# A change to a kernel

A Trainium2 kernel in Tile for eight cores. Each change is traced through the code before it is run; then its result is given, and at the end why.

## The inputs

From the reference program:

~~~python
D_MODEL = 1024
BATCH = 1
SEQ = 512
DEPTH = 2
HEAD_DIM = 64
MIX_WIDTH = D_MODEL
ATT_Q_HEADS = (MIX_WIDTH // 2) // HEAD_DIM
ATT_KV_HEADS = 2
ATT_GROUP = ATT_Q_HEADS // ATT_KV_HEADS
ATT_WIDTH = ATT_Q_HEADS * HEAD_DIM
ATT_KV_WIDTH = ATT_KV_HEADS * HEAD_DIM
WINDOW = 128
BLOCK = 128
RWKV_HEADS = (MIX_WIDTH // 4) // HEAD_DIM
RWKV_WIDTH = RWKV_HEADS * HEAD_DIM
DECAY_LORA = 64
ICLR_LORA = 64
GATE_LORA = 128
RWKV_GN_EPS = 64e-5
CONV_WIDTH = MIX_WIDTH - ATT_WIDTH - RWKV_WIDTH
CONV_K = 3
ATT_PROJ_WIDTH = ATT_WIDTH + 2 * ATT_KV_WIDTH
RWKV_SIZES = (RWKV_WIDTH, RWKV_WIDTH, RWKV_WIDTH, DECAY_LORA, ICLR_LORA, GATE_LORA)
RWKV_PROJ_WIDTH = 3 * RWKV_WIDTH + DECAY_LORA + ICLR_LORA + GATE_LORA
CONV_PROJ_WIDTH = 3 * CONV_WIDTH
PROJ_WIDTH = ATT_PROJ_WIDTH + RWKV_PROJ_WIDTH + CONV_PROJ_WIDTH
D_FF = 2816
N_MOD = 9
EPS = 1e-6
kernel_name = "hymba_style_hybrid_swa_rwkv7_shortconv_macaron_adaln"
_drawn_inputs = setup_float32
def setup_float32(seed: int = 0) -> dict:
    key = jax.random.key(0)
    ks = iter(jax.random.split(key, 32))
    nrm = lambda shape, s: jax.random.normal(next(ks), shape, jnp.float32) * s
    L, D = DEPTH, D_MODEL
    return {
        'x': nrm((BATCH, SEQ, D), 1.0),
        'c': nrm((BATCH, D), 1.0),
        'w_ada': nrm((L, D, N_MOD * D), 0.1 * D ** -0.5),
        'b_ada': nrm((L, N_MOD * D), 0.01),
        'g_ffn1': 1.0 + nrm((L, D), 0.05),
        'w_ffn1_in': nrm((L, D, 2 * D_FF), D ** -0.5),
        'w_ffn1_out': nrm((L, D_FF, D), D_FF ** -0.5),
        'g_mix': 1.0 + nrm((L, D), 0.05),
        'w_mix_in': nrm((L, D, PROJ_WIDTH), D ** -0.5),
        'w_mix_out': nrm((L, MIX_WIDTH, D), MIX_WIDTH ** -0.5),
        'att_q_gain': 1.0 + nrm((L, HEAD_DIM), 0.05),
        'att_k_gain': 1.0 + nrm((L, HEAD_DIM), 0.05),
        'att_sinks': nrm((L, ATT_Q_HEADS), 1.0),
        'rwkv_mu': jax.random.uniform(next(ks), (L, RWKV_PROJ_WIDTH), jnp.float32),
        'rwkv_w0': jax.random.uniform(next(ks), (L, RWKV_WIDTH), jnp.float32, -6.0, -1.0),
        'rwkv_w_w2': nrm((L, DECAY_LORA, RWKV_WIDTH), 0.1 * DECAY_LORA ** -0.5),
        'rwkv_a0': nrm((L, RWKV_WIDTH), 0.1),
        'rwkv_a_w2': nrm((L, ICLR_LORA, RWKV_WIDTH), 0.1 * ICLR_LORA ** -0.5),
        'rwkv_g_w2': nrm((L, GATE_LORA, RWKV_WIDTH), GATE_LORA ** -0.5),
        'rwkv_k_k': 1.0 + nrm((L, RWKV_WIDTH), 0.1),
        'rwkv_k_a': 1.0 + nrm((L, RWKV_WIDTH), 0.1),
        'rwkv_r_k': nrm((L, RWKV_HEADS, HEAD_DIM), 0.1),
        'rwkv_gn_w': 1.0 + nrm((L, RWKV_WIDTH), 0.05),
        'rwkv_gn_b': nrm((L, RWKV_WIDTH), 0.01),
        'conv_w': nrm((L, CONV_K, CONV_WIDTH), CONV_K ** -0.5),
        'g_ffn2': 1.0 + nrm((L, D), 0.05),
        'w_ffn2_in': nrm((L, D, 2 * D_FF), D ** -0.5),
        'w_ffn2_out': nrm((L, D_FF, D), D_FF ** -0.5),
    }
def setup_float32(seed=0):
    import zlib
    import numpy as np
    out = dict(_drawn_inputs(seed))
    spreads = {}
    factors = {'att_q_gain': 6.777,
     'att_k_gain': 7.327,
     'att_sinks': 12.419,
     'rwkv_w_w2': 8.0,
     'rwkv_a0': 3.526,
     'rwkv_a_w2': 3.645,
     'rwkv_gn_w': 3.338,
     'rwkv_gn_b': 8.0}
    for name, (base, spread) in spreads.items():
        noise = np.random.default_rng([zlib.crc32(name.encode()), seed]).standard_normal(out[name].shape)
        drawn = base * np.exp(spread * noise) if base else spread * noise
        out[name] = __import__('jax').numpy.asarray(drawn.astype(out[name].dtype))
    for name, factor in factors.items():
        out[name] = (out[name] * factor).astype(out[name].dtype)
    return out
def setup_inputs():
    return {k: jnp.asarray(v).astype(jnp.bfloat16) for k, v in setup_float32(0).items()}
~~~

## The kernel

This version passes the check below.

~~~python
from concourse import mybir
import concourse.bass as bass
from concourse.masks import make_identity
BF = mybir.dt.bfloat16
F32 = mybir.dt.float32
FH = mybir.dt.float16
I32 = mybir.dt.int32
ALU = mybir.AluOpType
AF = mybir.ActivationFunctionType
EPS = 1e-6
GN_EPS = 64e-5
NEG = -1e30
E05 = 0.6065306597126334
RSK, RS1, RS0 = 7.091169937227611, -3.334380736793054, 4.997306299611438
NP = 4
TOK = 512 // NP
OWN = TOK // 8
WB = 2
def input_shard_spec():
    return {}
def kernel(tc, ins, outs):
    nc = tc.nc
    V, S, T, Pl = nc.vector, nc.scalar, nc.tensor, nc.gpsimd
    r = nc.sync.partition_id()
    ra = nc.scalar.partition_id()
    head = r // 2
    kvh = r // 4
    oth = r + 1 - 2 * (r % 2)
    ds = bass.ds
    SYNC = mybir.DependencyInfo(mybir.DependencyClass.Sync, mybir.DependencyReason.DATA)
    hist = []
    small = []
    limit = [800000]
    def load(dst, src, nbytes, after=None):
        if not nbytes and after is None:
            nc.scalar.dma_start(dst, src)
            return
        i = nc.sync.dma_start(dst, src)
        for q in small[:2]:
            nc.sync.dma_start(*q)
        del small[:2]
        if after:
            tc.add_manual_dep(i.ins, after.ins.name, SYNC, reason="window")
        tot = 0
        for (j, b) in reversed(hist):
            tot += b
            if tot >= limit[0]:
                tc.add_manual_dep(i.ins, j.ins.name, SYNC, reason="pace")
                break
        hist.append((i, nbytes))
    import contextlib
    st = contextlib.ExitStack()
    with st, tc.block(name="body", schedule_with_timeline_sim=True):
        wp = st.enter_context(tc.sbuf_pool(name="wts", bufs=1))
        wp2 = st.enter_context(tc.sbuf_pool(name="wts2", bufs=2))
        cp = st.enter_context(tc.sbuf_pool(name="consts", bufs=1))
        wk = st.enter_context(tc.sbuf_pool(name="work", bufs=WB))
        ps2 = st.enter_context(tc.psum_pool(name="ps2", bufs=2))
        ps1 = st.enter_context(tc.psum_pool(name="ps1", bufs=1))
        def bank(tag, dt=F32, n=512):
            return (ps1 if tag in ("mm", "at") else ps2).tile([128, n], dt, name=tag)
        def wv(name, l):
            return ins[name][l].rearrange("(kt p) c -> p kt c", p=128)
        fin, fout, wmi, wmo = {}, {}, {}, {}
        def load_ffn_in(l, f, after=None):
            fin[l, f] = wp2.tile([128, 8, 704], BF, name="fin")
            wi = wv(f"w_ffn{f}_in", l)
            for k in range(2):
                for g in range(2):
                    load(fin[l, f][:, 4 * k:4 * k + 4, g * 352:(g + 1) * 352], wi[:, 4 * k:4 * k + 4, ds(r * 352 + g * 2816, 352)], 360448, after)
        def load_ffn_out(l, f, after=None):
            w = ins[f"w_ffn{f}_out"]
            fout[l, f] = wp2.tile([128, 3, 1024], BF, name="fout")
            for a in range(2):
                load(fout[l, f][:, a, :], w[l, ds(r * 352 + 128 * a, 128), :], 262144, after)
            Pl.memset(fout[l, f][0:32, 2, :], 0.0)
            load(fout[l, f][32:128, 2, :], w[l, ds(r * 352 + 256, 96), :], 196608, after)
        def load_mix(l, after=None):
            w = wmi[l] = wp.tile([128, 8, 736], BF, name=f"wmi{l}")
            s = wv("w_mix_in", l)
            def piece(dst, n, off):
                load(w[:, :, dst:dst + n], s[:, :, off if isinstance(off, slice) else ds(off, n)], 2048 * n * (2 if n < 256 else 1), after)
            piece(128, 64, head * 64 + 1024)
            piece(192, 64, head * 64 + 768)
            piece(256, 256, slice(1536, 1792))
            piece(512, 64, kvh * 64 + 640)
            piece(576, 32, r * 32 + 1280)
            piece(608, 32, oth * 32 + 1280)
            piece(0, 64, r * 64)
            piece(64, 64, kvh * 64 + 512)
            piece(640, 32, r * 32 + 1792)
            piece(672, 32, r * 32 + 2048)
            piece(704, 32, r * 32 + 2304)
            o = wmo[l] = wp.tile([128, 1024], BF, name=f"wmo{l}")
            load(o[0:64, :], ins["w_mix_out"][l, ds(r * 64, 64), :], 131072, after)
            load(o[64:96, :], ins["w_mix_out"][l, ds(r * 32 + 512, 32), :], 65536, after)
            load(o[96:128, :], ins["w_mix_out"][l, ds(r * 32 + 768, 32), :], 65536, after)
        vrow1 = cp.tile([128, 128], BF, name="vrow1")
        vrow2 = cp.tile([72, 128], BF, name="vrow2")
        vrow3 = cp.tile([32, 128], BF, name="vrow3")
        Pl.memset(vrow3[:], 0.0)
        kp = lambda ap: ap.rearrange("l (k p) -> (l k) p", p=128)
        warm = cp.tile([128, 1], F32, name="warm")
        V.memset(warm[:], 0.0)
        S.activation(warm[:], warm[:], AF.Tanh)
        crow = cp.tile([8, 128], BF, name="crow")
        nc.sync.dma_start(crow[:], kp(ins["c"][:, :]))
        wada = [wp.tile([128, 8, 1152], BF, name="wada")]
        for k in range(2):
            load(wada[0][:, 4 * k:4 * k + 4, 0:384], wv("w_ada", 0)[:, 4 * k:4 * k + 4, ds(r * 384, 384)], 393216)
        xo = wk.tile([128, 1024], BF, name="ho")
        for p in range(NP):
            load(xo[p * OWN:(p + 1) * OWN, :], ins["x"][0, ds(ra * OWN + p * TOK, OWN), :], 0)
        small.append((vrow1[0:8, :], kp(ins["c"][:, :])))
        small.append((vrow1[8:24, :], kp(ins["g_ffn1"][:, :])))
        small.append((vrow1[56:128, :], kp(ins["b_ada"][0:1, :])))
        small.append((vrow1[24:40, :], kp(ins["g_mix"][:, :])))
        small.append((vrow1[40:56, :], kp(ins["g_ffn2"][:, :])))
        mu = ins["rwkv_mu"]
        small.append((vrow3[0:2, 0:64], mu[:, ds(head * 64 + 256, 64)]))
        small.append((vrow3[0:2, 64:128], mu[:, ds(head * 64, 64)]))
        small.append((vrow3[2:4, :], mu[:, 768:896]))
        small.append((vrow3[4:6, :], mu[:, 896:1024]))
        small.append((vrow3[6:8, 64:96], mu[:, ds(r * 32 + 512, 32)]))
        small.append((vrow3[6:8, 96:128], mu[:, ds(oth * 32 + 512, 32)]))
        small.append((vrow3[8:10, 0:64], ins["rwkv_w0"][:, ds(head * 64, 64)]))
        small.append((vrow3[8:10, 64:128], ins["rwkv_a0"][:, ds(head * 64, 64)]))
        small.append((vrow3[10:12, 0:64], ins["rwkv_k_k"][:, ds(head * 64, 64)]))
        small.append((vrow3[12:14, 0:64], ins["rwkv_k_a"][:, ds(head * 64, 64)]))
        small.append((vrow3[14:16, 0:64], ins["rwkv_r_k"].rearrange("l h d -> l (h d)")[:, ds(head * 64, 64)]))
        small.append((vrow3[16:18, 0:32], ins["rwkv_gn_w"][:, ds(r * 32, 32)]))
        small.append((vrow3[18:20, 0:32], ins["rwkv_gn_b"][:, ds(r * 32, 32)]))
        small.append((vrow3[20:26, 0:32], ins["conv_w"].rearrange("l k c -> (l k) c")[:, ds(r * 32, 32)]))
        small.append((vrow3[26:28, 0:64], ins["att_q_gain"][:, :]))
        small.append((vrow3[28:30, 0:64], ins["att_k_gain"][:, :]))
        sinkb = cp.tile([128, 2], BF, name="sinkb")
        small.append((sinkb[:], ins["att_sinks"][:, ds(r, 1)].rearrange("l o -> o l").to_broadcast([128, 2])))
        w3 = cp.tile([128, 2, 128], BF, name="w3")
        V.memset(w3[:], 0.0)
        small.append((w3[0:64, :, 0:64], ins["rwkv_w_w2"].rearrange("l k c -> k l c")[:, :, ds(head * 64, 64)]))
        small.append((w3[64:128, :, 64:128], ins["rwkv_a_w2"].rearrange("l k c -> k l c")[:, :, ds(head * 64, 64)]))
        wg2 = cp.tile([128, 2, 32], BF, name="wg2")
        small.append((wg2[:], ins["rwkv_g_w2"].rearrange("l k c -> k l c")[:, :, ds(r * 32, 32)]))
        load_ffn_in(0, 1)
        load_ffn_out(0, 1)
        for k in range(4):
            load(wada[0][:, 2 * k:2 * k + 2, 384:1152], wv("w_ada", 0)[:, 2 * k:2 * k + 2, ds(r * 768 + 3072, 768)], 393216)
        load_mix(0)
        def load_later(after):
            load(vrow2[:], kp(ins["b_ada"][1:2, :]), 0, after)
            load_ffn_in(0, 2, after)
            load_ffn_out(0, 2, after)
            wada.append(wp.tile([128, 8, 1152], BF, name="wada"))
            for q in range(4):
                load(wada[1][:, 2 * q:2 * q + 2, :], wv("w_ada", 1)[:, 2 * q:2 * q + 2, ds(r * 1152, 1152)], 589824, after)
            load_ffn_in(1, 1, after)
            load_ffn_out(1, 1, after)
            load_mix(1, after)
        ident = cp.tile([128, 128], BF, name="ident")
        make_identity(nc, ident[:])
        identh = cp.tile([128, 128], FH, name="identh")
        V.tensor_copy(identh[:], ident[:])
        identf = cp.tile([128, 128], F32, name="identf")
        V.tensor_copy(identf[:], ident[:])
        nident = cp.tile([64, 64], BF, name="nident")
        V.tensor_scalar(nident[:], ident[0:64, 0:64], -1.0, None, op0=ALU.mult)
        onesD = cp.tile([128, 128], BF, name="onesD")
        V.memset(onesD[:], 1.0 / 1024.0)
        ones1 = cp.tile([128, 64], BF, name="ones1")
        V.memset(ones1[:], 1.0)
        onesf = cp.tile([128, 128], F32, name="onesf")
        V.memset(onesf[:], 1.0)
        blk2 = cp.tile([128, 2], BF, name="blk2")
        V.memset(blk2[:], 0.0)
        V.memset(blk2[0:64, 0:1], 1.0 / 64.0)
        V.memset(blk2[64:128, 1:2], 1.0 / 64.0)
        zcol = cp.tile([128, 4], F32, name="zcol")
        V.memset(zcol[:], 0.0)
        maskS = cp.tile([128, 256], BF, name="maskS")
        Pl.memset(maskS[:], 0.0)
        Pl.affine_select(out=maskS[:, 0:128], in_=maskS[:, 0:128], pattern=[[1, 128]], compare_op=ALU.is_gt,
                         fill=NEG, base=0, channel_multiplier=-1)
        Pl.affine_select(out=maskS[:, 128:256], in_=maskS[:, 128:256], pattern=[[-1, 128]], compare_op=ALU.is_ge,
                         fill=NEG, base=0, channel_multiplier=1)
        maskA = cp.tile([128, 256], F32, name="maskA")
        Pl.memset(maskA[:, 0:128], -1.0)
        Pl.memset(maskA[:, 128:256], 1.0)
        Pl.affine_select(out=maskA[:, 0:128], in_=maskA[:, 0:128], pattern=[[1, 128]], compare_op=ALU.is_gt,
                         fill=0.0, base=0, channel_multiplier=-1)
        Pl.affine_select(out=maskA[:, 128:256], in_=maskA[:, 128:256], pattern=[[1, 128]], compare_op=ALU.is_ge,
                         fill=0.0, base=0, channel_multiplier=-1)
        Pl.memset(maskA[0:64, 64:128], 0.0)
        Pl.memset(maskA[0:64, 192:256], 0.0)
        scm = cp.tile([64, 256], F32, name="scm")
        V.memset(scm[:], 1.0)
        for q in range(4):
            V.memset(scm[:, 64 * q:64 * q + 1], 0.0)
        bk2 = [cp.tile([128, 2, 2, 128], FH, name=f"bk2_{p}") for p in range(2)]
        for p in range(2):
            Pl.memset(bk2[p][:], 0.0)
        eps65 = cp.tile([64, 2, 4, 65], F32, name="eP65")
        V.memset(eps65[:], 1.0)
        mhalf = cp.tile([128, 1], F32, name="mhalf")
        V.memset(mhalf[:], -0.5)
        def rsqrt(x, shape, nm):
            sl = (slice(0, shape[0]),) + tuple(slice(0, s) for s in shape[1:])
            y = wk.tile([128] + shape[1:], F32, name=f"rsy_{nm}")[sl]
            t = wk.tile([128] + shape[1:], F32, name=f"rst_{nm}")[sl]
            if nm in ('g0', 'g1'):
                Pl.tensor_tensor(y, x, mhalf[sl[0]].to_broadcast(shape), op=ALU.pow)
                return y
            ti = wk.tile([128] + shape[1:], I32, name=f"rsi_{nm}")[sl]
            V.tensor_scalar(ti, x.bitcast(I32), 1, None, op0=ALU.arith_shift_right)
            V.tensor_scalar(y.bitcast(I32), ti, -1.0, 1597463007.0, op0=ALU.mult, op1=ALU.add)
            V.tensor_tensor(t, y, y, op=ALU.mult)
            V.tensor_tensor(t, t, x, op=ALU.mult)
            V.scalar_tensor_tensor(t, t, RS1, t, op0=ALU.add, op1=ALU.mult)
            V.scalar_tensor_tensor(y, t, RS0, y, op0=ALU.add, op1=ALU.mult)
            return y
        cT = cp.tile([128, 8], BF, name="cT")
        cth = cp.tile([128, 8], F32, name="cth")
        pcr = bank("at", BF, 1024)
        T.transpose(pcr[:, 0:8], crow[:], ident[0:8, 0:8])
        ccol = cp.tile([128, 8], F32, name="ccol")
        V.tensor_copy(ccol[:], pcr[:, 0:8])
        S.activation(cth[:], ccol[:], AF.Tanh, scale=0.5)
        V.scalar_tensor_tensor(cth[:], cth[:], 1.0, ccol[:], op0=ALU.add, op1=ALU.mult)
        V.tensor_scalar(cT[:], cth[:], 0.5, None, op0=ALU.mult)
        hres = [cp.tile([128, 8, OWN], F32, name=f"hres{p}") for p in range(NP)]
        px = bank("pj", BF, 1024)
        for kt in range(8):
            T.transpose(px[:, kt * 64:(kt + 1) * 64], xo[0:64, kt * 128:(kt + 1) * 128], ident[0:64, 0:64])
        xT = cp.tile([128, 8, 64], F32, name="xT")
        V.tensor_copy(xT[:].rearrange("p a b -> p (a b)"), px[:, 0:512])
        agb = [cp.tile([128, 8, 8, OWN], FH, name=f"agb{p}") for p in range(NP)]
        rsb = [cp.tile([128, 8, TOK], FH, name=f"rsb{p}") for p in range(NP)]
        snd = [cp.tile([128, 8, 8, OWN], FH, name=f"snd{p}") for p in range(NP)]
        hnb = [cp.tile([128, TOK], FH, name=f"hnb{p}") for p in range(NP)]
        mb = [cp.tile([128, 8, n], F32, name=f"mb{i}") for i, n in enumerate((3, 6, 9))]
        NS = 13 * NP + 3
        cc = st.enter_context(tc.collective(
            replica_groups=[list(range(8))],
            shared_outs=[t[:] for t in (*agb, *rsb, *mb)], sems=NS))
        sems = list(cc.sems)
        def gather(dst, src, pat="R p f -> S p R f"):
            s = sems.pop(0)
            n = cc.remote_dma_broadcast_einops(dst, src, remote_sem=s, repeat=pat)
            cc.wait_inc(s, n, acquire=[dst])
        def a2a(p):
            s = sems.pop(0)
            n = cc.remote_dma_broadcast_einops(rsb[p][:], snd[p][:].rearrange("p s a b -> p s (a b)"), remote_sem=s,
                                               rearrange="R p S f -> S p R f")
            cc.wait_inc(s, n, acquire=[rsb[p][:]])
        def ag(p):
            gather(agb[p][:].rearrange("p r a b -> p r (a b)"), hnb[p][:])
        def mod_part(l, c0, n, i):
            ps = bank("at")
            for j in range(n):
                for k in range(8):
                    T.matmul(ps[:, j:j + 1], wada[l][:, k, c0 + j * 128:c0 + (j + 1) * 128], cT[:, k:k + 1],
                             start=(k == 0), stop=(k == 7))
            ms = cp.tile([128, n], F32, name=f"ms{i}")
            V.tensor_copy(ms[:], ps[:, 0:n])
            gather(mb[i][:], ms[:])
        mods = {}
        def mod_cols(l, kind, m, sc, g):
            o = cp.tile([128, 8], F32, name=f"mod{l}_{m}")
            i, base = (2, 0) if l else ((0, 0) if m < 3 else (1, 24))
            src = mb[i][:].rearrange("p a b -> p (a b)")[:, m * 8 - base:m * 8 - base + 8]
            b = vT1[:, 56 + m * 8:64 + m * 8] if l == 0 else vT2[:, m * 8:m * 8 + 8]
            V.tensor_tensor(o[:], src, b, op=ALU.add)
            if kind == 1:
                V.scalar_tensor_tensor(o[:], o[:], 1.0, g, op0=ALU.add, op1=ALU.mult)
            if kind == 2:
                V.tensor_scalar(o[:], o[:], sc, sc, op0=ALU.mult, op1=ALU.add)
            mods[l, m] = o
        def mod_ready(l, ms):
            for m in ms:
                f = m // 3
                g = vT1[:, 8 + 16 * f + 8 * l:16 + 16 * f + 8 * l]
                mod_cols(l, m % 3, m, 1.0 if f == 1 else 0.25, g)
        def norm(p, l, f):
            G, Sh = mods[l, 3 * f + 1], mods[l, 3 * f]
            h = hres[p]
            sq = wk.tile([128, 8, OWN], BF, name="nsq")
            S.activation(sq[:], h[:], AF.Square)
            hg = wk.tile([128, 8, OWN], F32, name="nhg")
            V.tensor_tensor(hg[:], h[:], G[:].unsqueeze(2).to_broadcast([128, 8, OWN]), op=ALU.mult)
            ps = bank("mm")
            for kt in range(8):
                T.matmul(ps[:, 0:OWN], onesD[:], sq[:, kt, :], start=(kt == 0), stop=(kt == 7))
            x = wk.tile([128, OWN], F32, name="nx")
            V.tensor_scalar(x[:], ps[:, 0:OWN], EPS, RSK, op0=ALU.add, op1=ALU.mult)
            y = rsqrt(x[:], [128, OWN], "n")
            V.tensor_tensor(hg[:], hg[:], y.unsqueeze(1).to_broadcast([128, 8, OWN]), op=ALU.mult)
            V.tensor_tensor(hnb[p][:].rearrange("p (a b) -> p a b", b=OWN), hg[:],
                            Sh[:].unsqueeze(2).to_broadcast([128, 8, OWN]), op=ALU.add)
        def red(p, gate):
            ps = bank("mm")
            for R in range(8):
                T.matmul(ps[:, 0:TOK], ident[:], rsb[p][:, R, :], start=(R == 0), stop=(R == 7))
            t = wk.tile([128, 8, OWN], F32, name="redt")
            V.tensor_tensor(t[:], ps[:, 0:TOK].rearrange("p (a b) -> p a b", b=OWN),
                            gate[:].unsqueeze(2).to_broadcast([128, 8, OWN]), op=ALU.mult)
            V.tensor_tensor(hres[p][:], hres[p][:], t[:], op=ALU.add)
        def out_proj(p, mms, tag, split=False):
            for h in range(2):
                ps = bank(tag)
                for j in range(4):
                    kt = 4 * h + j
                    for i, (w, a) in enumerate(mms):
                        T.matmul(ps[:, j * TOK:(j + 1) * TOK], w[:, kt * 128:(kt + 1) * 128], a, start=(i == 0), stop=(i == len(mms) - 1))
                dst = snd[p][:, :, 4 * h:4 * h + 4, :].rearrange("p s k t -> p k s t")
                src = ps[:].rearrange("p (k s t) -> p k s t", s=8, t=OWN)
                if split and h:
                    V.tensor_copy(dst, src)
                else:
                    S.activation(dst, src, AF.Copy)
            a2a(p)
        def ffn(p, l, f, middle=None):
            wi, wo = fin[l, f], fout[l, f]
            tag = "rw1" if p % 2 and (f, p) != (2, 1) else "pj"
            pgu = [bank(tag), bank(tag)]
            for g in range(2):
                for m in range(3):
                    lo = g * 352 + (m * 128 if m < 2 else 224)
                    for kt in range(8):
                        last = T.matmul(pgu[g][:, m * TOK:(m + 1) * TOK].rearrange("p (s t) -> p s t", t=OWN),
                                        wi[:, kt, lo:lo + 128], agb[p][:, :, kt, :], start=(kt == 0), stop=(kt == 7))
            th = wk.tile([128, 3 * TOK], F32, name="fth")
            act = wk.tile([128, 3 * TOK], FH, name="fact")
            S.activation(th[:], pgu[0][:, 0:3 * TOK], AF.Tanh, scale=0.5)
            V.scalar_tensor_tensor(th[:], th[:], 1.0, pgu[0][:, 0:3 * TOK], op0=ALU.add, op1=ALU.mult)
            V.tensor_tensor(act[:], th[:], pgu[1][:, 0:3 * TOK], op=ALU.mult)
            if middle:
                middle(last)
            out_proj(p, [(wo[:, m, :], act[:, m * TOK:(m + 1) * TOK]) for m in range(3)], "rw0", split=(l == 1 and f == 2 and p == 3))
        carry, outs_mix, mixes, pins = {}, {}, {}, {}
        NOSYNC = mybir.DependencyInfo(mybir.DependencyClass.NoSync, mybir.DependencyReason.DATA)
        def mix(P, l, window=None):
            w = wmi[l]
            rw = f"rw{P}"
            c0 = 256 * P
            blk = lambda t, b: t[:, 128 * b:128 * b + 128]
            def proj(ps, p, lo, n):
                for kt in range(8):
                    o = T.matmul(ps[0:n].rearrange("p (s t) -> p s t", t=OWN), w[:, kt, lo:lo + n],
                                 agb[p][:, :, kt, :], start=(kt == 0), stop=(kt == 7))
                return o
            for b in range(2):
                pA = bank("pj")
                for i in (1, 0, 3, 2):
                    o = proj(pA[:, i * 128:(i + 1) * 128], 2 * P + b, (128, 256, 384, 512)[i], 128)
                S.activation(raw[:, :, 1 + c0 + 128 * b:129 + c0 + 128 * b], pA[:].rearrange("p (a t) -> p a t", t=128), AF.Copy)
            if window:
                window(o)
            m1 = bank("pj")
            m2 = bank("pj")
            for i, d in ((1, m1[:, 256:512]), (0, m1[:, 0:256]), (2, m2[:, 0:256])):
                T.matmul(d, dmu[:, l, i, 0, :], raw[:, i, 1 + c0:257 + c0], start=True, stop=False)
                T.matmul(d, dmu[:, l, i, 1, :], raw[:, i, c0:256 + c0], start=False, stop=True)
            for b in range(2):
                d, t0 = m2[:, 256 + 128 * b:384 + 128 * b], c0 + 128 * b
                T.matmul(d, raw[:, 3, 1 + t0:129 + t0], dmu[:, l, 3, 0, :], start=True, stop=False)
                T.matmul(d, raw[:, 3, t0:128 + t0], dmu[:, l, 3, 1, :], start=False, stop=True)
            P3 = wk.tile([128, 256], FH, name="P3")
            S.activation(P3[0:64, :], m1[0:64, 256:512], AF.Tanh)
            S.activation(P3[64:128, :], m1[64:128, 256:512], AF.Copy)
            kkc = vT3[0:64, 10 + l:11 + l]
            ps3 = bank(rw)
            T.matmul(ps3[:, 0:256], w3[:, l, :], P3[:], start=True, stop=True)
            th3 = wk.tile([128, 256], F32, name="th3")
            S.activation(th3[:], ps3[:, 0:256], AF.Tanh, scale=0.5, bias=hwa[:, l:l + 1])
            P2 = wk.tile([64, 2, 256], FH, name="P2")
            S.activation(P2[:, 0, :], m1[0:64, 0:256], AF.Copy)
            S.activation(P2[:, 1, :], m1[64:128, 0:256], AF.Copy)
            kr_, rr_ = P2[:, 0, :], P2[:, 1, :]
            sqk = wk.tile([64, 256], BF, name="sqk")
            S.activation(sqk[:], kr_, AF.Square, scale=kkc)
            for b in range(2):
                T.matmul(ps3[:, 256 + b:257 + b], blk(sqk, b), ones1[0:64, 0:1], start=True, stop=True)
            lw = wk.tile([64, 256], F32, name="lw")
            V.tensor_scalar(lw[:], th3[0:64, :], -0.5 * E05, -0.5 * E05, op0=ALU.mult, op1=ALU.add)
            cum = wk.tile([64, 256], F32, name="cum")
            V.tensor_tensor_scan(cum[:], scm[:], lw[:], 0.0, ALU.mult, ALU.add)
            ch = lambda t: t.rearrange("p (c t) -> p c t", t=64)
            eP = eps65[:, P]
            iP = wk.tile([64, 256], F32, name="iP")
            S.activation(iP[:], cum[:], AF.Exp, scale=-1.0)
            S.activation(eP[:, :, 1:65], ch(cum[:]), AF.Exp)
            ka = wk.tile([64, 2, 256], FH, name="ka")
            V.tensor_scalar(ka[:, 0, :], th3[64:128, :], hkk[:, l:l + 1], hkk[:, l:l + 1], op0=ALU.mult, op1=ALU.add)
            V.tensor_scalar(ka[:, 1, :], th3[64:128, :], hka[:, l:l + 1], oka[:, l:l + 1], op0=ALU.mult, op1=ALU.add)
            V.tensor_tensor(ka[:], ka[:], kr_.unsqueeze(1).to_broadcast([64, 2, 256]), op=ALU.mult)
            k2 = ka[:, 1, :]
            d2 = wk.tile([128, 2], F32, name="d2")
            V.tensor_scalar(d2[:], ps3[:, 256:258], 1e-24, None, op0=ALU.max)
            V.reciprocal(d2[:], d2[:])
            vtok = wk.tile([128, 2, 128], FH, name="vtok")
            S.activation(vtok[:].rearrange("p b c -> p (b c)"), m2[:, 256:512], AF.Copy)
            P4 = wk.tile([128, 256], FH, name="P4")
            S.activation(P4[:], m2[:, 0:256], AF.Tanh, scale=0.5)
            KR = wk.tile([64, 2, 256], BF, name="KR")
            BbKb = wk.tile([64, 2, 256], BF, name="BbKb")
            V.tensor_tensor(BbKb[:, 0, :], ka[:, 0, :], iP[:], op=ALU.mult)
            V.scalar_tensor_tensor(ch(KR[:, 0, :]), ch(kr_), kkc, eP[:, :, 0:64], op0=ALU.mult, op1=ALU.mult)
            V.tensor_tensor(BbKb[:, 1, :], ka[:, 1, :], iP[:], op=ALU.mult)
            psA = bank(rw)
            for a in range(2):
                for b in range(2):
                    T.matmul(psA[:, (2 * a + b) * 128:(2 * a + b + 1) * 128], blk(BbKb[:, a, :], b), blk(KR[:, 0, :], b),
                             start=True, stop=True)
            MS = wk.tile([128, 2, 2, 128], FH, name="MS")
            for b in range(2):
                V.scalar_tensor_tensor(MS[:, 0, b, :], psA[:, 128 * b:128 * b + 128], d2[:, b:b + 1], maskA[:, 0:128],
                                       op0=ALU.mult, op1=ALU.mult)
            V.tensor_tensor(MS[:, 1], psA[:, 256:512].rearrange("p (b c) -> p b c", c=128),
                            maskA[:, 0:128].unsqueeze(1).to_broadcast([128, 2, 128]), op=ALU.mult)
            V.tensor_tensor(ch(KR[:, 1, :]), ch(rr_), eP[:, :, 1:65], op=ALU.mult)
            rk = wk.tile([64, 256], FH, name="rk")
            Pl.tensor_tensor(rk[:], k2, rr_, op=ALU.mult)
            BK = wk.tile([64, 2, 4, 64], FH, name="BK")
            Pl.tensor_tensor(BK[:], BbKb[:].rearrange("p a (c t) -> p a c t", t=64),
                             eP[:, :, 64:65].unsqueeze(1).to_broadcast([64, 2, 4, 64]), op=ALU.mult)
            dP = wk.tile([64, 4, 64], F32, name="dP")
            pins[l, P] = Pl.tensor_tensor(dP[:], identf[0:64, 0:64].unsqueeze(1).to_broadcast([64, 4, 64]),
                             eP[:, :, 64:65].to_broadcast([64, 4, 64]), op=ALU.mult)
            pC = bank("pj")
            for b in range(2):
                proj(pC[:, 128 * b:128 * b + 128], 2 * P + b, 0, 128)
                o = proj(pC[:, 256 + 128 * b:384 + 128 * b], 2 * P + b, 640, 96)
            qk = wk.tile([128, 256], FH, name="qk")
            S.activation(qk[:], pC[:, 0:256], AF.Copy)
            csb = wk.tile([64, 256], FH, name="csb")
            S.activation(csb[:], pC[0:64, 256:512], AF.Copy)
            V.tensor_tensor(ubuf[:, 2 + c0:258 + c0], csb[32:64, :], pC[64:96, 256:512], op=ALU.mult)
            sqq = wk.tile([128, 256], BF, name="sqq")
            S.activation(sqq[:], qk[:], AF.Square)
            yall = wk.tile([128, 256], FH, name="yall")
            yield o
            kw = dict(skip_group_check=True)
            psm = bank("mm")
            T.matmul(psm[32:64, 256:512], dmu[:, l, 3, 0, 64:96], raw[:, 3, 1 + c0:257 + c0], start=True, stop=False, **kw)
            T.matmul(psm[32:64, 256:512], dmu[:, l, 3, 1, 64:96], raw[:, 3, c0:256 + c0], start=False, stop=True, **kw)
            for k in range(3):
                T.matmul(psm[0:32, 256:512], cwd[:, l, k, :], ubuf[:, c0 + k:c0 + k + 256], start=(k == 0), stop=(k == 2), **kw)
            T.matmul(psm[64:96, 0:256], wg2[:, l, :], P4[:], start=True, stop=True, **kw)
            T.matmul(psm[64:96, 256:512], rkm[:, l, :], rk[:], start=False, stop=True, **kw)
            gsb = wk.tile([32, 256], F32, name="gsb")
            S.activation(gsb[:], psm[64:96, 0:256], AF.Identity, scale=0.5, bias=hg2[:, l:l + 1])
            vf = wk.tile([32, 256], F32, name="vf")
            S.activation(vf[:], psm[32:64, 256:512], AF.Copy)
            bv = wk.tile([32, 256], F32, name="bv")
            V.tensor_tensor(bv[:], psm[64:96, 256:512], vf[:], op=ALU.mult)
            V.tensor_tensor(yall[96:128, :], psm[0:32, 256:512], csb[0:32, :], op=ALU.mult)
            yield o
            ptt = bank(rw, FH, 1024)
            for b in range(2):
                T.transpose(ptt[:, 128 * b:128 * b + 128], MS[:, 0, b, :], identh[:])
            N_ = wk.tile([128, 2, 128], FH, name="NN0")
            S.activation(N_[:].rearrange("p b c -> p (b c)"), ptt[:, 0:256], AF.Copy)
            X = bank(rw)
            for b in range(2):
                T.matmul(X[:, 128 * b:128 * b + 64], blk(KR[:, 0, :], b), nident[:], start=(b == 0), stop=True, skip_group_check=True)
                T.matmul(X[:, 128 * b + 64:128 * b + 128], MS[:, 1, b, :], vtok[:, b, 64:128], start=False, stop=True, skip_group_check=True)
            N0, N1 = [N_[:, b, :] for b in range(2)], [MS[:, 0, b, :] for b in range(2)]
            for j in range(6):
                if j < 5:
                    pN = bank(rw)
                    nn = wk.tile([128, 512], BF, name="NN")
                    for b in range(2):
                        T.matmul(pN[:, 256 + 128 * b:384 + 128 * b], N0[b], N1[b], start=True, stop=True)
                        if j < 4:
                            T.matmul(pN[:, 128 * b:128 * b + 128], N1[b], N0[b], start=True, stop=True)
                    lo_ = 0 if j < 4 else 256
                    S.activation(nn[:, lo_:512], pN[:, lo_:512], AF.Copy)
                xs = wk.tile([128, 256], BF, name="xs")
                V.tensor_copy(xs[:], X[:, 0:256])
                for b in range(2):
                    T.matmul(X[:, 128 * b:128 * b + 128], N1[b], blk(xs, b), start=False, stop=True, skip_group_check=True)
                N0, N1 = [blk(nn, b) for b in range(2)], [nn[:, 256 + 128 * b:384 + 128 * b] for b in range(2)]
            GH = wk.tile([128, 2, 128], FH, name="GH")
            for b in range(2):
                S.activation(GH[:, b, :], X[:, 128 * b:128 * b + 128], AF.Copy, scale=d2[:, b:b + 1])
            yield o
            pqk = bank("at")
            for b in range(2):
                T.matmul(pqk[:, 2 * b:2 * b + 2], blk(sqq, b), blk2[:], start=True, stop=True)
            stt = wk.tile([128, 4], F32, name="stt")
            V.tensor_scalar(stt[:], pqk[:, 0:4], EPS, RSK, op0=ALU.add, op1=ALU.mult)
            rs = rsqrt(stt[:], [128, 4], "s")
            rq8 = wk.tile([128, 4], F32, name="rq8")
            V.tensor_scalar(rq8[:], rs, 0.125, None, op0=ALU.mult)
            for b in range(2):
                dk = wk.tile([128, 128], FH, name="dk")
                V.tensor_scalar(dk[:], identh[:], rs[:, 2 * b + 1:2 * b + 2], None, op0=ALU.mult)
                T.matmul(pqk[64:128, 128 * b + 128:128 * b + 256], qkgB[:, l, :], dk[:], start=True, stop=True)
            kn = wk.tile([64, 256], FH, name="kn")
            V.tensor_tensor(kn[:], qk[64:128, :], pqk[64:128, 128:384], op=ALU.mult)
            psR = bank("at")
            for b in range(2):
                for a in range(2):
                    T.matmul(psR[:, (2 * a + b) * 128:(2 * a + b + 1) * 128], blk(BbKb[:, a, :], b), blk(KR[:, 1, :], b),
                             start=True, stop=True)
            MR = wk.tile([128, 2, 2, 128], FH, name="MR")
            V.tensor_tensor(MR[:].rearrange("p a b c -> p (a b) c"), psR[:].rearrange("p (a c) -> p a c", c=128),
                            maskA[:, 128:256].unsqueeze(1).to_broadcast([128, 4, 128]), op=ALU.mult)
            sc = bank("at")
            knp = [carry.get("kn"), kn[:, 0:128]]
            vtp = [carry.get("vtok"), vtok[:, 0, 0:64]]
            lo = [0 if P else 128, 0]
            for b in range(2):
                q, o_ = qk[0:64, 128 * b:128 * b + 128], 256 * b
                T.matmul(sc[:, o_ + lo[b]:o_ + 256], ident[:], maskS[:, lo[b]:256], start=True, stop=False)
                if lo[b] == 0:
                    T.matmul(sc[:, o_:o_ + 128], q, knp[b], start=False, stop=False)
                T.matmul(sc[:, o_ + 128:o_ + 256], q, kn[:, 128 * b:128 * b + 128], start=False, stop=True)
            nm = wk.tile([128, 2], F32, name="nm")
            if P:
                V.tensor_reduce(nm[:], sc[:].rearrange("p (b c) -> p b c", c=256), axis=mybir.AxisListType.X, op=ALU.max)
            else:
                for b in range(2):
                    V.tensor_reduce(nm[:, b:b + 1], sc[:, 256 * b + lo[b]:256 * b + 256], axis=mybir.AxisListType.X, op=ALU.max)
            V.tensor_tensor(nm[:], nm[:], rq8[:].rearrange("p (b j) -> p b j", j=2)[:, :, 0], op=ALU.mult)
            V.tensor_scalar(nm[:], nm[:], sinkf[:, l:l + 1], -1.0, op0=ALU.max, op1=ALU.mult)
            pr = wk.tile([128, 512], FH, name="pr")
            den = wk.tile([128, 2], F32, name="den")
            for b in range(2):
                sl = slice(256 * b + lo[b], 256 * b + 256)
                S.activation(pr[:, sl], sc[:, sl], AF.Exp, bias=nm[:, b:b + 1], scale=rq8[:, 2 * b:2 * b + 1], accum_out=den[:, b:b + 1])
            es = wk.tile([128, 2], F32, name="es")
            S.activation(es[:], nm[:], AF.Exp, bias=sinkf[:, l:l + 1])
            V.tensor_tensor(den[:], den[:], es[:], op=ALU.add)
            V.reciprocal(den[:], den[:])
            pTp = bank("at")
            for b in range(2):
                dn = wk.tile([128, 128], FH, name="dn")
                V.tensor_scalar(dn[:], identh[:], den[:, b:b + 1], None, op0=ALU.mult)
                for j in range(lo[b] // 128, 2):
                    c = 256 * b + 128 * j
                    T.matmul(pTp[:, c:c + 128], pr[:, c:c + 128], dn[:], start=True, stop=True)
            pT = wk.tile([128, 512], FH, name="pT")
            S.activation(pT[:, lo[0]:512], pTp[:, lo[0]:512], AF.Copy)
            psO = bank("at")
            kw = dict(skip_group_check=True)
            for b in range(2):
                o_ = psO[0:64, 128 * b:128 * b + 128]
                if lo[b] == 0:
                    T.matmul(o_, vtp[b], pT[:, 256 * b:256 * b + 128], start=True, stop=False)
                T.matmul(o_, vtok[:, b, 0:64], pT[:, 256 * b + 128:256 * b + 256], start=(lo[b] > 0), stop=True)
            S.activation(yall[0:64, :], psO[0:64, 0:256], AF.Copy)
            carry["kn"], carry["vtok"] = kn[:, 128:256], vtok[:, 1, 0:64]
            yield o
            pbk = bank(rw, FH, 1024)
            for b in range(2):
                for a in range(2):
                    T.transpose(pbk[:, 128 * b + 64 * a:128 * b + 64 * a + 64],
                                BK[:, a, 2 * b:2 * b + 2, :].rearrange("p c t -> p (c t)"), identh[0:64, 0:64])
            pbv = pbk[:, 0:256].rearrange("p (b k) -> p b k", k=128)
            S.activation(bk2[P][0:64, :, 0, :], pbv[0:64], AF.Copy)
            S.activation(bk2[P][64:128, :, 1, :], pbv[64:128], AF.Copy)
            yn = wk.tile([128, 2, 32], FH, name="yn")
            mv = wk.tile([128, 2, 2], F32, name="mv")
            xv = wk.tile([128, 2], F32, name="xv")
            Ys, ETs, Qps = [], [], []
            M = carry.get("M") if P else None
            for b in range(2):
                ps = bank(rw)
                Y, psE, psQ = ps[:, 0:64], ps[0:64, 64:192], ps[0:64, 192:320]
                psS = ps[0:64, 320:448]
                G_, H_ = GH[:, b, 0:64], GH[:, b, 64:128]
                vr, bk = vtok[:, b, 64:128], bk2[P][:, b]
                ncs = 1 if (P == 1 and b == 1) else 2
                T.matmul(Y, MR[:, 0, b, :], H_, start=True, stop=False, **kw)
                T.matmul(psE.rearrange("p (c k) -> p c k", k=64), G_, bk[:, :, 0:64], start=False, stop=True, **kw)
                T.matmul(psQ, G_, MR[:, 0, b, :], start=False, stop=True, **kw)
                for c in range(ncs):
                    o_ = psS[:, 64 * c:64 * c + 64]
                    T.matmul(o_, bk[:, c, 0:64], H_, start=False, stop=False, **kw)
                    T.matmul(o_, bk[:, c, 64:128], vr, start=False, stop=True, **kw)
                T.matmul(Y, MR[:, 1, b, :], vr, start=False, stop=True, **kw)
                ET = wk.tile([64, 2, 64], FH, name="ET")
                V.tensor_tensor(ET[:], psE.rearrange("p (c k) -> p c k", k=64), dP[:, 2 * b:2 * b + 2, :], op=ALU.add)
                Qp = wk.tile([64, 128], FH, name="Qp")
                V.tensor_tensor(Qp[:], psQ, blk(KR[:, 1, :], b), op=ALU.add)
                Ys.append((ps, psS, ncs))
                ETs.append(ET)
                Qps.append(Qp)
            for b in range(2):
                ps, psS, ncs = Ys[b]
                Ms = []
                for c in range(2):
                    Ms.append(M)
                    if c >= ncs:
                        break
                    o_ = psS[:, 64 * c:64 * c + 64]
                    if M is not None:
                        T.matmul(o_, ETs[b][:, c, :], M[:], start=False, stop=True, **kw)
                    M = wk.tile([64, 64], FH, name=f"M{2 * b + c}")
                    V.tensor_copy(M[:], o_)
                for c in range(2):
                    if Ms[c] is not None:
                        T.matmul(ps[64 * c:64 * c + 64, 0:64], Qps[b][:, 64 * c:64 * c + 64], Ms[c][:], start=False, stop=True, **kw)
                bst = wk.tile([128, 6], F32, name="bst")
                V.bn_stats(bst[:], ps[:, 0:64])
                V.bn_aggr(mv[:, b, :], bst[:])
            carry["M"] = M
            V.tensor_scalar(xv[:], mv[:, :, 1], GN_EPS, None, op0=ALU.add)
            rg = rsqrt(xv[:], [128, 2], f"g{P}")
            for b in range(2):
                V.tensor_scalar(yn[:, b, :], Ys[b][0][:, 0:32], mv[:, b, 0:1], rg[:, b:b + 1], op0=ALU.subtract, op1=ALU.mult)
            psT = bank(rw, FH, 1024)
            for b in range(2):
                T.transpose(psT[0:32, 128 * b:128 * b + 128], yn[:, b, :], identh[:])
            y1 = wk.tile([32, 256], F32, name="y1")
            V.scalar_tensor_tensor(y1[:], psT[0:32, 0:256], vT3[0:32, 16 + l:17 + l], bv[:], op0=ALU.mult, op1=ALU.add)
            V.scalar_tensor_tensor(yall[64:96, :], y1[:], vT3[0:32, 18 + l:19 + l], gsb[:], op0=ALU.add, op1=ALU.mult)
            for b in range(2):
                outs_mix[l, 2 * P + b] = (wmo[l][:], blk(yall, b))
            yield o
        mod_part(0, 0, 3, 0)
        sq0 = cp.tile([128, 8, 64], BF, name="sq0")
        S.activation(sq0[:].rearrange("p a b -> p (a b)"), px[:, 0:512], AF.Square)
        ps = bank("mm")
        for kt in range(8):
            T.matmul(ps[:, 0:64], onesD[:], sq0[:, kt, :], start=(kt == 0), stop=(kt == 7))
        x0 = cp.tile([128, 64], F32, name="x0")
        V.tensor_scalar(x0[:], ps[:, 0:64], EPS, RSK, op0=ALU.add, op1=ALU.mult)
        y0 = rsqrt(x0[:], [128, 64], "0")
        vT1 = cp.tile([128, 128], F32, name="vT1")
        pt = bank("at", BF, 1024)
        T.transpose(pt[:, 0:128], vrow1[:], ident[:])
        V.tensor_copy(vT1[:], pt[:, 0:128])
        mod_ready(0, (0, 1, 2))
        G0, S0 = mods[0, 1], mods[0, 0]
        hg0 = cp.tile([128, 8, 64], F32, name="hg0")
        V.tensor_tensor(hg0[:], xT[:], G0[:].unsqueeze(2).to_broadcast([128, 8, 64]), op=ALU.mult)
        for p in range(NP):
            sl = slice(p * OWN, (p + 1) * OWN)
            V.tensor_tensor(hg0[:, :, sl], hg0[:, :, sl], y0[:, sl].unsqueeze(1).to_broadcast([128, 8, OWN]), op=ALU.mult)
            V.tensor_tensor(hnb[p][:].rearrange("p (a b) -> p a b", b=OWN), hg0[:, :, sl],
                            S0[:].unsqueeze(2).to_broadcast([128, 8, OWN]), op=ALU.add)
            ag(p)
        for p in range(NP):
            Pl.tensor_copy(hres[p][:], xT[:, :, p * OWN:(p + 1) * OWN])
        vT3 = cp.tile([128, 32], F32, name="vT3")
        omu = cp.tile([128, 8], F32, name="omu")
        hwa = cp.tile([128, 2], F32, name="hwa")
        hka = cp.tile([64, 2], F32, name="hka")
        hkk = cp.tile([64, 2], F32, name="hkk")
        oka = cp.tile([64, 2], F32, name="oka")
        qkg = cp.tile([64, 2], F32, name="qkg")
        rkm = cp.tile([64, 2, 32], FH, name="rkm")
        sinkf = cp.tile([128, 2], F32, name="sinkf")
        def small_consts():
            pt3 = bank("at", BF, 1024)
            T.transpose(pt3[:, 0:32], vrow3[:], ident[0:32, 0:32])
            V.tensor_copy(vT3[:], pt3[:, 0:32])
            V.tensor_scalar(omu[:], vT3[:, 0:8], -1.0, 1.0, op0=ALU.mult, op1=ALU.add)
            V.tensor_scalar(hwa[:], vT3[:, 8:10], 0.5, None, op0=ALU.mult)
            V.tensor_scalar(hkk[:], vT3[0:64, 10:12], 0.5, None, op0=ALU.mult)
            V.tensor_scalar(hka[:], vT3[0:64, 12:14], 0.5, None, op0=ALU.mult)
            V.tensor_scalar(oka[:], vT3[0:64, 12:14], -0.5, 1.0, op0=ALU.mult, op1=ALU.add)
            V.tensor_tensor(qkg[:], vT3[0:64, 26:28], vT3[0:64, 28:30], op=ALU.mult)
            V.tensor_tensor(rkm[:], onesf[0:64, 0:64].rearrange("p (l c) -> p l c", c=32), vT3[0:64, 14:16].unsqueeze(2).to_broadcast([64, 2, 32]), op=ALU.mult)
            tc.keep_in_program_order(V.tensor_copy(sinkf[:], sinkb[:]))
        dmu = cp.tile([128, 2, 4, 2, 128], FH, name="dmu")
        cwd = cp.tile([32, 2, 3, 32], FH, name="cwd")
        qkgB = cp.tile([128, 2, 64], FH, name="qkgB")
        hg2 = cp.tile([32, 2], F32, name="hg2")
        raw = cp.tile([128, 4, 513], FH, name="raw")
        Pl.memset(raw[:, :, 0:1], 0.0)
        ubuf = cp.tile([32, 514], FH, name="ubuf")
        Pl.memset(ubuf[:, 0:2], 0.0)
        def mix_consts(l):
            for i in range(4):
                S.activation(dmu[:, l, i, 0, :], identh[:], AF.Copy, scale=omu[:, 2 * i + l:2 * i + l + 1])
                S.activation(dmu[:, l, i, 1, :], identh[:], AF.Copy, scale=vT3[:, 2 * i + l:2 * i + l + 1])
            for k in range(3):
                V.tensor_scalar(cwd[:, l, k, :], identh[0:32, 0:32], vT3[0:32, 20 + 3 * l + k:21 + 3 * l + k], None, op0=ALU.mult)
            dq = cp.tile([64, 64], F32, name=f"dq{l}")
            V.tensor_scalar(dq[:], identf[0:64, 0:64], qkg[:, l:l + 1], None, op0=ALU.mult)
            pk = bank("at")
            T.matmul(pk[:, 0:64], onesf[0:64, :], dq[:], start=True, stop=True)
            T.matmul(pk[0:32, 64:65], wg2[:, l, :], ones1[:, 0:1], start=True, stop=True)
            V.tensor_copy(qkgB[:, l, :], pk[:, 0:64])
            V.tensor_scalar(hg2[:, l:l + 1], pk[0:32, 64:65], 0.5, None, op0=ALU.mult)
        vT2 = cp.tile([128, 72], F32, name="vT2")
        stages = []
        for l in range(2):
            for f in range(3):
                stages.append((l, f))
        def reduce_next(i, p):
            l, f = stages[i]
            red(p, mods[l, 3 * f + 2])
            if i < 5:
                norm(p, *stages[i + 1])
                return
            V.tensor_copy(hnb[p][:].bitcast(BF), hres[p][:].rearrange("p a b -> p (a b)"))
        def gather_next(i, p):
            if i < 5:
                ag(p)
                return
            hb, ab = hnb[p][:].bitcast(BF), agb[p][:].bitcast(BF)
            gather(ab, hb.rearrange("p (k t) -> p k t", t=OWN), "R p k t -> S p k R t")
        def finish(p):
            ab = agb[p][:].bitcast(BF)
            po = bank(f"rw{p % 2}", BF, 1024)
            for kt in range(8):
                T.transpose(po[:, kt * 128:(kt + 1) * 128], ab[:, kt, :, :].rearrange("p r t -> p (r t)"), ident[:])
            ho = wk.tile([128, 1024], BF, name="ho")
            V.tensor_copy(ho[:, 0:512], po[:, 0:512])
            S.activation(ho[:, 512:1024], po[:, 512:1024], AF.Copy)
            nc.sync.dma_start(outs[0][0, p * TOK:(p + 1) * TOK, :], ho[:])
        def rest_of_mods(last):
            with tc.issue_after(last.ins):
                mod_part(0, 384, 6, 1)
                mod_ready(0, range(3, 9))
        def mix_setup(last):
            with tc.issue_after(last.ins):
                small_consts()
                mix_consts(0)
        def both(last):
            rest_of_mods(last)
            mix_setup(last)
        def mods1(last):
            with tc.issue_after(last.ins):
                pt2 = bank("at", BF, 1024)
                T.transpose(pt2[:, 0:72], vrow2[:], ident[0:72, 0:72])
                V.tensor_copy(vT2[:], pt2[:, 0:72])
                mod_part(1, 0, 9, 2)
                mod_ready(1, range(9))
        def window1(o):
            load_ffn_in(1, 2, o)
            load_ffn_out(1, 2, o)
        middle = {(0, 1): both, (2, 0): lambda o: mix_consts(1)}
        prog = "C00 C01 R00 C02 R01 C03 R02 R03 C10 D10 D10 D10 D10 O10 O11 M00 C12 D12 D12 D12 D12 R10 R11 O12 O13 R12 R13  C20 C21 R20 C22 R21 C23 R22 C30 R23 C31 R30 C32 R31 C33 R32 R33 C40 D40 D40 D40 D40 C42 O40 O41 D42 D42 R40 R41 D42 D42 O42 O43 R42 R43  C50 C51 R50 C52 R51 C53 R52 F50 F51 R53 F52 F53"
        for ev in prog.split():
            i, p = int(ev[1]), int(ev[2])
            l, f = stages[i]
            if ev[0] == "O":
                out_proj(p, [outs_mix[l, p]], f"rw{p // 2}")
                if p == 0 and (l, 1) in pins:
                    tc.add_manual_dep(cc.last_trigger.ins, pins[l, 1].ins.name, NOSYNC, reason="queue")
            elif ev[0] == "F":
                finish(p)
            elif ev[0] in "RN":
                with tc.high_priority() if f != 1 else contextlib.nullcontext():
                    reduce_next(i, p)
                if ev[0] == "R":
                    gather_next(i, p)
            elif ev[0] == "G":
                gather_next(i, p)
            elif ev[0] == "D":
                next(mixes[i, p])
            elif ev[0] == "M":
                mods1(o)
            elif f == 1:
                steps = mix(p // 2, l, None if p else (load_later, window1)[l])
                o = next(steps)
                mixes[i, p] = steps
            else:
                ffn(p, l, 1 if f == 0 else 2, middle.get((i, p)))
~~~

## The check

Each version is built for the chip and then run in the instruction-level simulator with its race detector on. The run must end, and the outputs must be finite and agree with the reference within bounds. A version can fail by a data race, a semaphore race, a deadlock, NaN or inf, wrong values, a read of memory that it has not written, or a refusal by the build. The simulator fills memory that was never written with NaN and refuses most reads of bytes that still belong to an earlier tile. Tile gives a tile its slot at its first write; tiles of one tag take their slots in the order in which the code first writes them, while other ready work may be reordered; a deadlock over slots is found when the kernel is built.

## Change 1, to the kernel above

~~~diff
--- before.py
+++ after.py
@@ -109,8 +109,7 @@
         for k in range(2):
             load(wada[0][:, 4 * k:4 * k + 4, 0:384], wv("w_ada", 0)[:, 4 * k:4 * k + 4, ds(r * 384, 384)], 393216)
         xo = wk.tile([128, 1024], BF, name="ho")
-        for p in range(NP):
-            load(xo[p * OWN:(p + 1) * OWN, :], ins["x"][0, ds(ra * OWN + p * TOK, OWN), :], 0)
+        load(xo[0:64, :].rearrange("(p t) d -> p t d", p=NP), ins["x"][0].rearrange("(p q) d -> p q d", p=NP)[:, ds(ra * OWN, OWN), :], 0)
         small.append((vrow1[0:8, :], kp(ins["c"][:, :])))
         small.append((vrow1[8:24, :], kp(ins["g_ffn1"][:, :])))
         small.append((vrow1[56:128, :], kp(ins["b_ada"][0:1, :])))
~~~

### Trace

1. The diff has one hunk. Four `load(xo[p * OWN:(p + 1) * OWN, :], ...)` calls become one. The destination becomes `xo[0:64, :].rearrange("(p t) d -> p t d", p=NP)`, and the source becomes `ins["x"][0]` split by `"(p q) d -> p q d"` and cut at `ds(ra * OWN, OWN)`. It touches tile `xo` (tag `ho`, pool `work`), the scalar DMA queue and the register `ra`. No PSUM bank or named semaphore changes.

2. Source indices. `NP` = 4, `TOK` = 128, `OWN` = 16. `ins["x"][0]` is [512, 1024], so the split gives [4, 128, 1024], and the slice gives [4, 16, 1024]. Element (p, t) is token 128p + 16·ra + t. The old source was `ra * OWN + p * TOK` plus t: the same token. For core 7 and p = 3 the last token is 384 + 112 + 15 = 511, inside 512.

3. Queue and register. `load` with `nbytes` 0 and no `after` takes `nc.scalar.dma_start(dst, src)`, and `ra` comes from `nc.scalar.partition_id()`, so the register belongs to the issuing engine. `hist` and `small` are not touched on this path, so pacing and the small loads keep their order.

4. Destination shape. `xo[0:64, :]` is 64 partitions by 1024 bf16, 2048 bytes per partition. The split gives [4, 16, 1024], matching the source count of 65,536 elements. As steps over the tensor: dim 0 is 16 rows, count 4; dim 1 is 1 row, count 16; dim 2 is 1, count 1024. In dims 0 and 1 the source steps 131,072 and 1024, which do not fold (16 × 1024 = 16,384). The printed call therefore hands the DMA a three-dim pattern whose second dim steps whole partitions.

5. Is that second dim legal on the SBUF side? The Trainium skill's page on DMA says that an SBUF-side pattern whose non-leading dim steps whole partitions builds and runs but mis-addresses: the partition comes from dim 0 only, and later steps stay inside that partition's row. The exception is a destination walked through a DGE shape register; the dynamic value here is a source offset, and no line sets a shape register for `xo`. The suspicion stays open and is followed below.

6. By that reading, trip p = 0, t = 0 writes partition 0, bytes 0 to 2047 of `xo`. Trip t = 1 stays in partition 0 and writes bytes 2048 to 4095, already beyond the tile row. Trip t = 15 ends at byte 32,768, which is 30,720 past the row. For p = 1, 2, 3 the partitions are 16, 32 and 48, the last trip again at +30,720. Only partitions 0, 16, 32 and 48 of `xo` get data.

7. Who reads `xo`? `T.transpose(px[:, kt * 64:(kt + 1) * 64], xo[0:64, kt * 128:(kt + 1) * 128], ident[0:64, 0:64])` reads all 64 partitions for kt = 0 to 7. No other line writes `xo`, and it is the first tile of tag `ho`, whose later tiles come in `finish`. Partitions 1 to 15, 17 to 31, 33 to 47 and 49 to 63 are thus read without a write: 60 of 64. The bytes past the row belong to whatever else is allocated there, so the write also leaves its tile.

8. Ordering. The transpose depends on `xo` through Tile's tracking, and the single DMA completes with its full increment. If the pattern were addressed flat, the write would cover exactly `xo[0:64, :]` and the transposes would wait for it. No new wait cycle appears: one DMA replaces four with no dependency of its own. The outermost size 4 only limits the engines to 4, a matter of speed.

9. Weighing. Token indices, the register's engine and the dependency all close. What remains is the partition step in a later dim of an SBUF operand. Its first effect is a write outside `xo`'s row and a read of 60 partitions that nobody filled, on every schedule; NaN in the outputs would come after that. A builder refusal, or a simulator that indexes the pattern flat and gets the old bytes, is the remaining uncertainty. The forecast is a failure by access to unwritten or foreign memory.

Verdict before the run: it reads memory that it has not written, or goes out of bounds (chance of passing: 37 in 100).

### Result

The version read memory that it had not written, or went out of bounds.

~~~text
concourse.bass_interp.WorkerFailure: Worker process crashed during simulation: 1 (exit code 1), 2 (exit code 1), 3 (exit code 1), 4 (exit code 1), 5 (exit code 1), 6 (exit code 1), 7 (exit code 1), 8 (exit code 1)
Worker 1 raised ValueError: ho_129: access pattern [[16384, 4], [1, 16384]] at element offset 0, with 2-byte elements, spans bytes [0, 32768) of each partition, counted from the tensor's first byte there, but the tensor's bytes there are [0, 2048). On trn2 a run past the end does not wrap into the next partition: it lands on whatever is allocated after the tensor in the same one. Keep the access inside the tensor, or allocate one tensor that covers the whole range
(The other workers' errors are in this exception's `raised`, and on stderr.)
~~~

## Trying a fix

Steps 5 and 6 found this. Worker 1's `[[16384, 4], [1, 16384]]` on `ho_129` is `xo` with the t and d dims folded, spanning 32768 bytes against a 2048-byte row. A single DMA needs one partition dim: token t and feature block fold, leaving p free.

~~~diff
--- before.py
+++ after.py
@@ -110,5 +110,6 @@
             load(wada[0][:, 4 * k:4 * k + 4, 0:384], wv("w_ada", 0)[:, 4 * k:4 * k + 4, ds(r * 384, 384)], 393216)
         xo = wk.tile([128, 1024], BF, name="ho")
-        load(xo[0:64, :].rearrange("(p t) d -> p t d", p=NP), ins["x"][0].rearrange("(p q) d -> p q d", p=NP)[:, ds(ra * OWN, OWN), :], 0)
+        xr = ins["x"][0].rearrange("a (k c) -> (a k) c", c=128).rearrange("(p q) c -> q p c", p=NP)
+        load(xo[:, 0:512].rearrange("q (p c) -> q p c", p=NP), xr[ds(ra * (8 * OWN), 8 * OWN), :, :], 0)
         small.append((vrow1[0:8, :], kp(ins["c"][:, :])))
         small.append((vrow1[8:24, :], kp(ins["g_ffn1"][:, :])))
@@ -228,8 +229,9 @@
         hres = [cp.tile([128, 8, OWN], F32, name=f"hres{p}") for p in range(NP)]
         px = bank("pj", BF, 1024)
-        for kt in range(8):
-            T.transpose(px[:, kt * 64:(kt + 1) * 64], xo[0:64, kt * 128:(kt + 1) * 128], ident[0:64, 0:64])
+        for p in range(NP):
+            T.transpose(px[:, p * 128:(p + 1) * 128], xo[:, p * 128:(p + 1) * 128], ident[:])
         xT = cp.tile([128, 8, 64], F32, name="xT")
-        V.tensor_copy(xT[:].rearrange("p a b -> p (a b)"), px[:, 0:512])
+        pxv = px[:, 0:512].rearrange("p (b a) -> p a b", a=8)
+        V.tensor_copy(xT[:], pxv)
         agb = [cp.tile([128, 8, 8, OWN], FH, name=f"agb{p}") for p in range(NP)]
         rsb = [cp.tile([128, 8, TOK], FH, name=f"rsb{p}") for p in range(NP)]
@@ -620,5 +622,5 @@
         mod_part(0, 0, 3, 0)
         sq0 = cp.tile([128, 8, 64], BF, name="sq0")
-        S.activation(sq0[:].rearrange("p a b -> p (a b)"), px[:, 0:512], AF.Square)
+        S.activation(sq0[:], pxv, AF.Square)
         ps = bank("mm")
         for kt in range(8):
~~~

Partition 8t + kt now holds four runs of 128 elements, 1024 bytes, inside the row, and every byte read is written. After the four transposes, column 8(16p + t) + kt is feature block kt of local token 16p + t; `pxv` restores the old order for both readers. The last source row is 1023 of 1024 per p. No tile grows. The remaining risk is the builder's handling of the two-stage source view or the stepped PSUM read. Chance of passing: 88 in 100.

The patched version passed the check.

The run confirms that the build takes the two-stage source view and the stepped PSUM read, and that the outputs agree; it was not run on a chip. The patch cures the fault and keeps the single DMA, with no added order. It gives up the old `xo` layout: both readers of `px` now go through `pxv`, and each token row arrives as eight runs of 256 bytes. The code shows no other place to mend.

## Why change 1 failed

The deciding rule is that the partition comes from dim 0 only, as the Trainium skill's DMA page states, and that a run past the row's end continues in the same partition, as both that page and the message state. Before the change, each of the four loads named its 16 partitions in dim 0 and one row of 2048 bytes in each, which protected these lines.

A chip would be harmed: the skill page, measured on trn2, has such a DMA run and write whatever lies after the tensor. Partitions 0, 16, 32 and 48 would each take 30720 foreign bytes, and 60 of the 64 rows that the transposes read would stay unfilled (not run).

The trace in hindsight. The forecast was right. Step 5 decided it, with step 6's arithmetic.

Step 4 is false in "hands the DMA a three-dim pattern": the message prints two dims, because rows of 1024 taken 16 at a time join into one run. The spill is the same.

Step 9's write outside the row and its read of 60 partitions that nobody filled are what a chip would meet. In this check neither its write outside the row nor its read of 60 partitions is carried out: the check stops at the destination pattern, and the message reports no read.

The result settles both doubts of step 9: the build did not refuse the kernel, and the simulator does not index the pattern flat. The patched version shows that one DMA was possible, once token and feature block together fill dim 0 and `p` lies within the row.

To carry over. When several DMAs into an SBUF tile are merged by a rearrange, check that all the partitions remain in dim 0 of the SBUF side and that the later dims together stay within the tile's bytes per partition (a destination walked through a DGE shape register may step partitions in later dims); here a split of the partition axis put 16 rows into one.
